# A change to a kernel

A Trainium2 kernel in raw Bass. Each change is traced through the code before it is run; then its result is given, and at the end why.

## The inputs

From the reference program:

~~~python
D_MODEL = 1024
BATCH = 1
SEQ = 256
DEPTH = 2
N_MEM = 256
HEAD_DIM = 64
MIX_WIDTH = D_MODEL
MEM_HEADS = 4
MEM_WIDTH = MEM_HEADS * HEAD_DIM
MAIN_WIDTH = MIX_WIDTH - MEM_WIDTH
SB_HEADS = MAIN_WIDTH // HEAD_DIM
CONV_WIDTH = 3
D_FF = -(-8 * D_MODEL // (3 * 256)) * 256
N_A_LAYERS = DEPTH // 2
N_B_LAYERS = DEPTH - N_A_LAYERS
BLOCK_Q = 128
EPS = 1e-6
DEPTH_2 = 1
GRID_W = 64
CTX_LEN = 256
N_MOD = 6
SGU_WIDTH = 1024
SGU_CHUNK = 128
SGU_GROUPS = 8
SGU_GROUP_DIM = SGU_WIDTH // SGU_GROUPS
GLA_HEADS = 4
GLA_KEY_DIM = D_MODEL // 2
GLA_VAL_DIM = D_MODEL
GLA_HEAD_K = GLA_KEY_DIM // GLA_HEADS
GLA_HEAD_V = GLA_VAL_DIM // GLA_HEADS
GLA_RANK = 16
GLA_GATE_NORMALIZER = 16.0
GLA_CHUNK = 64
D_FF_2 = 2816
CONV_K = 3
IN_SPLITS = (SGU_WIDTH, SGU_WIDTH, GLA_KEY_DIM, GLA_VAL_DIM, D_MODEL, D_MODEL, GLA_KEY_DIM, GLA_VAL_DIM, 2 * GLA_RANK)
D_IN = sum(IN_SPLITS)
OFF_KVG = sum(IN_SPLITS[:6])
_drawn_inputs = setup_inputs
def setup_inputs(seed=0):
    out = dict(first_inputs(seed))
    for name, value in second_inputs(seed + 1).items():
        if name != "x":
            out[name + "_2"] = value
    return out
def setup_inputs(seed=0):
    import zlib
    import numpy as np
    out = dict(_drawn_inputs(seed))
    spreads = {}
    factors = {'kv_norm': 17.176,
     'ffn_norm': 3.302,
     'mem_norm': 8.0,
     'final_norm': 2.761,
     'ctx_2': 3.027,
     'c_ctx_2': 4.365,
     'b_ada_2': 5.273,
     'sgu_ln_g_2': 26.73,
     'sgu_ln_b_2': 200.0,
     'sgu_b_2': 13.506,
     'gla_w2_2': 3.039,
     'gla_b2_2': 8.0,
     'gla_norm_g_2': 15.176,
     'ffn_conv_b_2': 64.0,
     'norm2_g_2': 5.302}
    for name, (base, spread) in spreads.items():
        noise = np.random.default_rng([zlib.crc32(name.encode()), seed]).standard_normal(out[name].shape)
        drawn = base * np.exp(spread * noise) if base else spread * noise
        out[name] = __import__('jax').numpy.asarray(drawn.astype(out[name].dtype))
    for name, factor in factors.items():
        out[name] = (out[name] * factor).astype(out[name].dtype)
    return out
~~~

## The kernel

This version passes the check below. Parts that the changes do not touch are left out, as marked.

~~~python
from contextlib import ExitStack, contextmanager
import numpy as np
import concourse.bass as bass
from concourse import mybir
P = 128
D = 1024
KC = D // P
T = 256
TT = T // P
FF = 2816
FC = FF // P
HD = 64
MAIN = 768
MC = MAIN // P
SBH = MAIN // HD
MEMH = 4
NMOD = 48
GH = 4
GCH = 64
GN = T // GCH
ROWS, COLS = 4, 64
RANK = 16
EPS = 1e-6
RING = 4
# ... lines 25 to 27 left out
ACT = mybir.ActivationFunctionType
ALU = mybir.AluOpType
AX = mybir.AxisListType.X
EN = mybir.EngineType
ENGINES = [EN.PE, EN.Activation, EN.DVE, EN.Pool, EN.SP]
FFN_SLOTS = 3 * FC
N_SLOTS = (2 * (2 + 2) + 20 + KC + FFN_SLOTS + 12 + KC + KC + FFN_SLOTS + NMOD + 13
           + 8 + 8 + 1 + 4 + 4 + 8 + 8 + 8 + 8 + 3 * KC + FFN_SLOTS)
VEC_PARTS = [("mem_norm", 8), ("mix0", 8), ("mix1", 8), ("kv", 8), ("ffn0", 8), ("ffn1", 8), ("final", 8),
             ("norm1", 8), ("norm2", 8), ("final2", 8), ("conv", 3 * MC), ("b_ada", NMOD),
             ("gla_b2", 2 * GH), ("gla_g", 8), ("fconv", 9 * FC), ("fconv_b", FC), ("c", 16)]
VEC_AT, VEC_N = {}, 0
for _name, _n in VEC_PARTS:
    VEC_AT[_name] = VEC_N
    VEC_N += _n
class Mark:
    def __init__(self, counter, n, loop):
        self.counter, self.n, self.loop = counter, n, loop
    def value(self):
        if self.loop is None:
            return self.n
        per = self.loop.per.get(self.counter, 0)
        if self.loop.open:
            return self.n + self.loop.i * per
        return self.n + (self.loop.count - 1) * per
class Counter:
    def __init__(self, sem):
        self.sem, self.n, self.loop = sem, 0, None
    def after(self, instruction):
        instruction.then_inc(self.sem, 1)
        self.n += 1
        return Mark(self, self.n, self.loop)
    def last(self):
        return Mark(self, self.n, self.loop)
class Loop:
    def __init__(self, i, count, per):
        self.i, self.count, self.per, self.open = i, count, per, True
def wait(engine, *marks):
    for m in marks:
        if m is not None:
            engine.wait_ge(m.counter.sem, m.value())
def build(nc, stream, vec, xT, memT, ctxT, sq_consts, masks, scan_mask, sgu_bc, sgu_wT, gla_w2, out):
    pe, act, dve, pool, sp = nc.tensor, nc.scalar, nc.vector, nc.gpsimd, nc.sync
    with ExitStack() as ctx:
        def sb(name, shape, dt=F32):
            return ctx.enter_context(nc.sbuf_tensor(name, shape, dt))
        def sem(name):
            return ctx.enter_context(nc.semaphore(name))
        raw = [sb(f"raw{r}", [P, D]) for r in range(RING)]
        w_hi = [sb(f"w_hi{r}", [P, D], F32R) for r in range(RING)]
        w_lo = [sb(f"w_lo{r}", [P, D], F32R) for r in range(RING)]
        X = sb("X", [P, KC, T])
        H = (sb("H_hi", [P, KC, T], F32R), sb("H_lo", [P, KC, T], F32R))
        Y = (sb("Y_hi", [P, KC, T], F32R), sb("Y_lo", [P, KC, T], F32R))
        SQ = sb("SQ", [P, KC, T])
        RS = sb("RS", [P, 2, T])
        G = (sb("G_hi", [P, T], F32R), sb("G_lo", [P, T], F32R))
        GF = sb("GF", [P, 2, T])
        consts = sb("consts", [P, 4, P])
        mask_sb = sb("mask_sb", [P, 3, P], U32)
        scan_m = sb("scan_m", [P, GH * T])
        V = sb("V", [P, VEC_N])
        MOD = sb("MOD", [P, NMOD, 2])
        GS = sb("GS", [P, 3, KC])
        CW = sb("CW", [P, KC, P], F32R)
        ROWS4 = sb("ROWS4", [4, 512])
        EPS_COL = sb("EPS_COL", [P, 1])[:]
        CSF = sb("CSF", [P, KC, 2])
        small = sb("small", [P, 64])
        W2 = sb("W2", [P, 512])
        LR = sb("LR", [P, T])
        ARENA = sb("ARENA", [P, 24832])
        def area(at, *shape):
            n = int(np.prod(shape))
            assert at + n <= 24832
            v = ARENA[:, at:at + n]
            if len(shape) == 1:
                return v
            names = "abc"[:len(shape)]
            return v.rearrange(f"p ({' '.join(names)}) -> p {' '.join(names)}",
                               **{names[i]: shape[i] for i in range(1, len(shape))})
        PS = ctx.enter_context(nc.psum_tensor("PS", [P, 8, 512], F32))
        loaded = [sem(f"loaded{r}") for r in range(RING)]
        s_first, s_second = sem("first_loads"), sem("second_loads")
        s_late = sem("late_loads")
        s_out = sem("stored")
        hi, lo, used = Counter(sem("split_hi")), Counter(sem("split_lo")), Counter(sem("slot_used"))
        cP, cA, cD, cG = (Counter(sem(f"{e}_steps")) for e in ("pe", "act", "dve", "pool"))
        counters = [hi, lo, used, cP, cA, cD, cG]
        @contextmanager
        def loop(count, slots, act_steps, dve_steps, pool_steps=0):
            per = {hi: slots, lo: slots, used: slots, cA: act_steps, cD: dve_steps,
                   cG: pool_steps}
            assert slots % RING == 0
            start = [c.n for c in counters]
            with nc.Fori(0, count, engines=ENGINES) as i:
                this = Loop(i, count, per)
                for c in counters:
                    c.loop = this
                yield i
            this.open = False
            for c, n in zip(counters, start):
                c.loop = None
                assert c.n - n == per.get(c, 0), (c.sem, c.n - n, per.get(c, 0))
                c.n = n + count * per.get(c, 0)
        def refill():
            n = hi.n
            if n >= N_SLOTS:
                return
            r, this = n % RING, hi.loop
            step = 0 if this is None else this.i * this.per[hi]
            if n >= RING:
                sp.wait_ge(lo.sem, step + (n - RING + 1))
            sp.dma_start(raw[r][:], stream[n] if this is None else
                         stream[bass.ds(step + n, 1)].rearrange("a p n -> (a p) n")).then_inc(loaded[r], 16)
            act.wait_ge(loaded[r], (0 if this is None else this.i * (16 * this.per[hi] // RING))
                        + 16 * (n // RING + 1))
            if n >= RING:
                act.wait_ge(used.sem, step + (n - RING + 1))
            m = hi.after(act.activation(w_hi[r][:], raw[r][:], ACT.Copy))
            wait(dve, m)
            lo.after(dve.tensor_tensor(w_lo[r][:], raw[r][:], w_hi[r][:], ALU.subtract))
        def slot():
            n = used.n
            pe.wait_ge(lo.sem, n + 1 + (0 if used.loop is None else used.loop.i * used.loop.per[used]))
            return n % RING
        free = {b: [] for b in range(8)}
        def claim(*banks):
            for b in banks:
                wait(pe, *free[b])
                free[b] = []
        def emptied(banks, *marks):
            for b in banks:
                free[b] = list(marks)
        def mm3(o, wh, wl, xh, xl, start, stop):
            pe.matmul(o, wh, xh, start=start, stop=False, skip_group_check=True)
            pe.matmul(o, wh, xl, start=False, stop=False, skip_group_check=True)
            return pe.matmul(o, wl, xh, start=False, stop=stop, skip_group_check=True)
        def mm(o, w, x, start=True, stop=True):
            return pe.matmul(o, w, x, start=start, stop=stop, skip_group_check=True)
        def tall_slot(o, h, ready=()):
            r = slot()
            for k in range(KC):
                if ready:
                    wait(pe, ready[k])
                w = slice(k * P, (k + 1) * P)
                last = mm3(o, w_hi[r][:, w], w_lo[r][:, w], h[0][:, k], h[1][:, k], k == 0, k == KC - 1)
            return used.after(last)
        def wide_slot(outs, h, width, part):
            r = slot()
            per = D // width
            for kk in range(per):
                k = part * per + kk
                w = slice(kk * width, (kk + 1) * width)
                for t, o in enumerate(outs):
                    tk = slice(t * P, (t + 1) * P)
                    mm(o, h[0][:, k, tk], w_hi[r][:, w], k == 0, False)
                    mm(o, h[1][:, k, tk], w_hi[r][:, w], False, False)
                    last = mm(o, h[0][:, k, tk], w_lo[r][:, w], False, k == KC - 1)
            return used.after(last)
        def gain(name, c):
            at = VEC_AT[name] + c
            return V[:, at:at + 1]
        def fence(*engines):
            for e in engines:
                wait(e, cA.last(), cD.last(), cG.last())
        def run(tasks):
            while tasks:
                try:
                    next(tasks[0])
                    return
                except StopIteration:
                    tasks.pop(0)
        def finish(tasks):
            while tasks:
                run(tasks)
        def project(count, h, evac, bg=None, ready=(), bg_steps=1):
            def one(i, straight):
                b = used.n % RING
                if straight:
                    claim(b)
                m = tall_slot(PS[:, b, 0:T], h, ready if straight and i == 0 else ())
                marks = evac(i, PS[:, b, 0:T], m)
                if straight:
                    emptied([b], *marks)
                refill()
            k0 = 0
            if count >= 2 * RING and bg is None and not ready:
                claim(0, 1, 2, 3)
                k0 = count // RING * RING
                with loop(count // RING, RING, *[RING * s for s in evac.steps]) as i:
                    for k in range(RING):
                        one(i * RING + k, False)
                emptied(range(4), cA.last(), cD.last())
            for k in range(k0, count):
                one(k, True)
                for _ in range(bg_steps):
                    run(bg)
        def project_tokens(width, h, dst, banks, bg=None, bg_steps=1):
            claim(*banks)
            for part in range(KC * width // D):
                m = wide_slot([PS[:, b, 0:width] for b in banks], h, width, part)
                if part == KC * width // D - 1:
                    wait(act, m)
                    m = cA.after(act.activation(dst, PS[:, banks[0]:banks[1] + 1, 0:width], ACT.Copy))
                    emptied(banks, m)
                refill()
                for _ in range(bg_steps):
                    run(bg)
            return m
        def at_chunk(buf, i):
            if type(i) is int:
                return buf[:, i]
            return buf[:, bass.ds(i, 1)].rearrange("p a t -> p (a t)")
        def copy_out(buf, before=None):
            def evac(i, o, m):
                wait(act, m, before)
                return [cA.after(act.activation(at_chunk(buf, i), o, ACT.Copy))]
            evac.steps = (1, 0)
            return evac
        def split(src, dst, ready, shift=None, low=None):
            wait(act, ready)
            if shift is None:
                a = cA.after(act.activation(dst[0], src, ACT.Copy))
                if low is not None:
                    wait(pool, a, ready)
                    return cG.after(pool.tensor_tensor(dst[1], src, dst[0], ALU.subtract))
                wait(dve, a, ready)
                return cD.after(dve.tensor_tensor(dst[1], src, dst[0], ALU.subtract))
            a = cA.after(act.activation(dst[0], src, ACT.Identity, bias=shift))
            wait(dve, a, ready)
            return cD.after(dve.scalar_tensor_tensor(dst[1], src, shift, dst[0], ALU.add, ALU.subtract))
        def power(dst, src, scale, m):
            wait(act, m)
            m = cA.after(act.activation(dst, src, ACT.Ln, bias=EPS_COL, scale=scale))
            wait(act, m)
            return cA.after(act.activation(dst, dst, ACT.Exp, scale=-0.5))
        def squares(src, ready, at=SQ):
            marks = []
            for c in range(0, KC, 2):
                wait(act, *(ready[c:c + 2] if type(ready) is list else [ready]))
                m = cA.after(act.activation(at[:, c:c + 2], src[:, c:c + 2], ACT.Square))
                marks += [m, m]
            return marks
        def sum_squares(marks, b=4, at=SQ):
            claim(b)
            for k in range(KC):
                wait(pe, marks[k])
                last = mm(PS[:, b, 0:T], ONES, at[:, k], k == 0, k == KC - 1)
            return cP.after(last)
        def inverse_rms(m, dst, b=4):
            m = power(dst, PS[:, b, 0:T], 1.0 / D, m)
            emptied([b], m)
            return m
        def apply_norm(src, g, rs, m_rs, dst, shift=None, via=SQ):
            wait(dve, m_rs)
            marks, outs = [], []
            for c in range(KC + 1):
                if c < KC:
                    marks.append(cD.after(dve.scalar_tensor_tensor(via[:, c], src[:, c], g(c), rs,
                                                                   ALU.mult, ALU.mult)))
                if c:
                    k = c - 1
                    outs.append(split(via[:, k], (dst[0][:, k], dst[1][:, k]), marks[k], shift and shift(k),
                                      low="pool" if shift is None and k % 2 else None))
                yield
            return outs
        def whole(task):
            while True:
                try:
                    next(task)
                except StopIteration as e:
                    return e.value
        def silu_set():
            act.preload_act_table(ACT.Silu)
        def exp_set():
            act.preload_act_table_set("natural_log_exp_and_others")
        MEM = area(0, KC, T)
        n_first = n_second = 0
        for dst, src in ((V[:], vec), (consts[:], sq_consts), (MEM, memT), (X[:], xT)):
            sp.dma_start(dst, src).then_inc(s_first, 16)
            n_first += 16
        for dst, src in ((mask_sb[:], masks), (scan_m[:], scan_mask), (W2[0:RANK, :], gla_w2[0]),
                         (W2[32:32 + RANK, :], gla_w2[1])):
            pool.dma_start(dst, src).then_inc(s_second, 16)
            n_second += 16
        IDENT, ONES, TRI, SEL = consts[:, 0], consts[:, 1], consts[:, 2], consts[0:4, 3, 0:2]
        m0 = cD.after(dve.memset(CW[:].bitcast(U32), 0))
        m1 = cD.after(dve.memset(EPS_COL, EPS))
        for e in (pe, act, dve, pool):
            e.wait_ge(s_first, n_first)
        for _ in range(RING):
            refill()
        cv = V[:, VEC_AT["c"]:VEC_AT["c"] + 16].rearrange("p (k b) -> p k b", b=2)
        m = cA.after(act.activation(CSF[:], cv, ACT.Silu))
        wait(act, m0)
        m_cw = split(CSF[:], (CW[:, :, 0:2], CW[:, :, 2:4]), m)
        def modulation(g, rows=2, cols=3):
            claim(rows)
            wait(pe, m_cw)
            for part in range(4):
                r = slot()
                for kk in range(2):
                    k = part * 2 + kk
                    w = slice(kk * 512, (kk + 1) * 512)
                    mm(PS[:, rows, :], CW[:, k], w_hi[r][:, w], k == 0, False)
                    last = mm(PS[:, rows, :], CW[:, k], w_lo[r][:, w], False, k == KC - 1)
                m = used.after(last)
                refill()
            wait(act, m)
            if mod_read:
                wait(act, mod_read[-1])
            m = cA.after(act.activation(ROWS4[0:4, :], PS[0:4, rows, :], ACT.Copy))
            emptied([rows], m)
            def turn():
                claim(cols)
                wait(pe, m)
                for i in range(4):
                    last = mm(PS[:, cols, 2 * i:2 * i + 2], ROWS4[0:4, i * P:(i + 1) * P], SEL, i == 0, True)
                t = cP.after(last)
                mod_read.append(t)
                wait(dve, t)
                at = VEC_AT["b_ada"] + 4 * g
                d = cD.after(dve.tensor_tensor(
                    MOD[:, 4 * g:4 * g + 4], PS[:, cols, 0:8].rearrange("p (c b) -> p c b", b=2),
                    V[:, at:at + 4].unsqueeze(2).to_broadcast([P, 4, 2]), ALU.add))
                emptied([cols], d)
            return turn
        mod_read = []
        KM = [area(19712 + 512 * l, 2, T) for l in range(2)]
        VM = [area(20736 + 512 * l, TT, 256) for l in range(2)]
        exp_set()
        sq = squares(MEM, None)
        turn = modulation(0, rows=0, cols=1)
        turn()
        m_rs = inverse_rms(sum_squares(sq), RS[:, 0])
        mem_ready = apply_norm(MEM, lambda c: gain("mem_norm", c), RS[:, 0], m_rs, Y)
        mem_ready = whole(mem_ready)
        turn = modulation(1, rows=2, cols=3)
        def first_norm():
            nonlocal h_ready
            wait(act, cD.last(), cG.last())
            sq = squares(X, None)
            yield
            s = sum_squares(sq, 5)
            yield
            m_rs = inverse_rms(s, RS[:, 1], 5)
            yield
            h_ready = yield from apply_norm(X, lambda c: gain("mix0", c), RS[:, 1], m_rs, H)
        h_ready = None
        bg = [first_norm()]
        for l in range(2):
            project(2, Y, copy_out(KM[l]), bg, mem_ready if l == 0 else (), bg_steps=2)
            if l == 0:
                turn()
            m_vm = project_tokens(256, Y, VM[l], (6, 7), bg, bg_steps=2)
        finish(bg)
        def memory_attention(q, l, EX, PT, ready, bs, os, dst):
            wait(pe, ready)
            claim(*bs)
            for h in range(MEMH):
                c, o = h // 2, HD * (h % 2)
                for t in range(TT):
                    last = mm(PS[:, bs[h], t * T:(t + 1) * T], q[o:o + HD, c, t * P:(t + 1) * P],
# ... lines 392 to 431 left out
            for h in range(MEMH):
# ... lines 433 to 437 left out
                if h % 2:
                    m = cP.after(last)
                    yield
                    m = split(PS[:, os[c], 0:T], (dst[0][:, MC + c], dst[1][:, MC + c]), m)
                    emptied([os[c]], m)
                    y_ready[MC + c] = m
            yield
        y_ready = [None] * KC
        def down(ready, first=False, final=False):
            r = slot()
            wait(pe, ready)
            for c in range(KC):
                w = slice(c * P, (c + 1) * P)
                last = mm3(PS[:, 4 + c // 2, (c % 2) * T:(c % 2 + 1) * T], w_hi[r][:, w], w_lo[r][:, w],
                           G[0][:], G[1][:], first and c % 2 == 0, final)
            return used.after(last)
        def hidden(d, after_down=None):
            wait(act, after_down)
            split(GF[:, 1], (G[0][:], G[1][:]), d)
        JB = 4
        def ffn(pair, ready, steps, last_loops=0, bg=None):
# ... lines 459 to 464 left out
            hidden(pair(1, 1, before, ()), down(before, first=True))
            refill()
            run(bg)
            loops = (FC - 2) // JB - last_loops
            with loop(loops, 3 * JB, JB * steps[0], JB * steps[1], JB * steps[2]) as i:
                for k in range(JB):
                    before = cD.last()
                    hidden(pair(i * JB + (2 + k), k % 2, before, ()), down(before))
                    refill()
            for j in range(2 + JB * loops, FC):
                before = cD.last()
                hidden(pair(j, j % 2, before, ()), down(before))
                refill()
            m = down(cD.last(), final=True)
            emptied(range(4), cA.last(), cD.last())
            refill()
            return m
        def swiglu_pair(j, parity, before, ready):
            gb, ub = 2 * parity, 2 * parity + 1
            m = tall_slot(PS[:, gb, 0:T], H, ready)
            wait(act, m, before)
            a = cA.after(act.activation(GF[:, 0], PS[:, gb, 0:T], ACT.Silu))
            refill()
            m = tall_slot(PS[:, ub, 0:T], H)
            wait(dve, m, a, before)
            d = cD.after(dve.tensor_tensor(GF[:, 1], PS[:, ub, 0:T], GF[:, 0], ALU.mult))
            refill()
            return d
        def add_down(m, scale=None):
# ... lines 494 to 508 left out
        class Residual:
            def __init__(self, scale=None):
                self.scale, self.squares = scale, []
            def __call__(self, i, o, m):
                wait(dve, m)
                if self.scale is None:
                    d = cD.after(dve.tensor_tensor(X[:, i], o, X[:, i], ALU.add))
                else:
                    d = cD.after(dve.scalar_tensor_tensor(X[:, i], o, self.scale(i), X[:, i],
                                                          ALU.mult, ALU.add))
                wait(act, d)
                self.squares.append(cA.after(act.activation(SQ[:, i], X[:, i], ACT.Square)))
                return [d]
            def sums(self):
                claim(4)
                for k in range(KC):
                    yield
                    wait(pe, self.squares[k])
                    last = mm(PS[:, 4, 0:T], ONES, SQ[:, k], k == 0, k == KC - 1)
                self.mark = cP.after(last)
        def output_projection(y, ready, scale=None):
            fence(act)
            res = Residual(scale)
            bg = [res.sums()]
            project(KC, y, res, bg, ready)
            finish(bg)
            return res.mark
        QP = area(0, 2, T)
        CG = area(1024, MC, T)
        CU = area(5120, MC, T + 2)
        CV = area(6784, MC, T)
        m_pad = cD.after(dve.memset(CU[:, :, 0:2], 0.0))
        conv_ready = [None] * MC
        def tap3(t, c):
            at = VEC_AT["conv"] + t * MC + c
            return V[:, at:at + 1]
# ... lines 545 to 559 left out
        def keep_c(i, o, m):
            wait(act, m)
            c_ready.append(cA.after(act.activation(CG[:, i], o, ACT.Copy)))
            return [c_ready[-1]]
        def gate_b(i, o, m):
            wait(dve, m, conv_ready[i])
            d = cD.after(dve.tensor_tensor(CV[:, i], o, CV[:, i], ALU.mult))
            y_ready[i] = split(CV[:, i], (Y[0][:, i], Y[1][:, i]), d)
            return [d]
        fence(act)
        project(2, H, copy_out(QP), None, h_ready)
        bg = [memory_attention(QP, 0, area(8448, 8, T), area(10496, 4, 512), cA.last(),
                               (4, 5, 6, 7), (4, 5), Y)]
# ... lines 573 to 577 left out
        m_rs = inverse_rms(s, RS[:, 0])
# ... lines 579 to 583 left out
        KS = area(21760, MC, T)
        VS = area(23296, TT, MAIN)
# ... lines 586 to 588 left out
        sq = squares(X, x_ready)
        turn = modulation(3)
        s = sum_squares(sq)
        m_rs = inverse_rms(s, RS[:, 0])
# ... lines 593 to 595 left out
        def kv_norm():
            nonlocal kv_ready
            fence(dve)
            kv_ready = yield from apply_norm(X, lambda c: gain("kv", c), RS[:, 0], m_rs, Y)
        turn()
        fence(act)
        kv_ready = None
        bg = [kv_norm()]
        project(2, H, copy_out(QB1[:, MC:KC]), bg, h_ready, bg_steps=2)
        bg.append(memory_attention(QB1[:, MC:KC], 1, area(11392, 8, T), area(13440, 4, 512), cA.last(),
                                   (4, 5, 6, 7), (4, 5), H))
        project(MC, H, copy_out(QB1), bg, bg_steps=2)
        m_q = cA.last()
        NB = 3 * P
        HG = 2
        NG = SBH // HG
        IN_FLIGHT = 3
        ZS = area(2048, IN_FLIGHT * HG, NB)
        LN = area(4352, IN_FLIGHT * HG, NB)
        AM = area(6656, SBH, NB)
        FMASK = area(11264, P)
        causal = mask_sb[:, 0]
        def in_flight(g):
            g = g % IN_FLIGHT
            return slice(g * HG, (g + 1) * HG)
# ... lines 621 to 679 left out
        def stick_breaking():
            fence(dve)
            dve.wait_ge(s_second, n_second)
            m = cD.after(dve.memset(AM.bitcast(U32), 0))
            m = cD.after(dve.tensor_copy(FMASK, causal))
# ... lines 685 to 704 left out
        def stick_output():
            for c in range(MC):
                b = 4 + c // 2
                if c % 2 == 0:
                    claim(b)
                wait(pe, am[c * 2 // HG])
                for i in range(2):
                    h, o = 2 * c + i, HD * i
                    ot = PS[o:o + HD, b, (c % 2) * T:(c % 2 + 1) * T]
                    mm(ot, VS[:, 0, h * HD:(h + 1) * HD], AM[:, h, 0:T], c % 2 == 0, False)
                    last = mm(ot[:, P:T], VS[:, 1, h * HD:(h + 1) * HD], AM[:, h, T:NB], False, True)
                m = cP.after(last)
                if c % 2:
                    y = (H[0][:, c - 1:c + 1], H[1][:, c - 1:c + 1])
                    m = split(PS[:, b].rearrange("p (c t) -> p c t", c=2), y, m)
                    emptied([b], m)
                    y_ready[c - 1] = y_ready[c] = m
                yield
        k_marks = []
        def keep_k(i, o, m):
            wait(act, m)
            k_marks.append(cA.after(act.activation(KS[:, i], o, ACT.Copy)))
            return [k_marks[-1]]
        bg.append(stick_breaking())
        project(MC, Y, keep_k, bg, kv_ready, bg_steps=2)
        project_tokens(512, Y, VS[:, :, 0:512], (0, 1), bg, 2)
        m_v = project_tokens(256, Y, VS[:, :, 512:768], (2, 3), bg, 2)
        finish(bg)
        wait(pe, m_v)
        bg = [stick_output()]
        finish(bg)
        s = output_projection(H, y_ready)
        CTX = area(4096, KC, T)
        n_late = 0
        fence(sp)
        BC = area(20736, 3, D)
        WS = area(23808, KC, P)
        for dst, src in ((CTX, ctxT), (BC, sgu_bc), (WS, sgu_wT)):
            sp.dma_start(dst, src).then_inc(s_late, 16)
            n_late += 16
        m_rs = inverse_rms(s, RS[:, 0])
        turn = modulation(5)
        ready = whole(apply_norm(X, lambda c: gain("ffn1", c), RS[:, 0], m_rs, H))
        turn()
        SH1, SC1, G1, SH2, SC2, G2 = (lambda c, b=0, k=k: MOD[:, 8 * k + c, b:b + 1] for k in range(6))
        def scaled_gain(i, k, b, name):
            at = VEC_AT[name]
            wait(dve, cD.last())
            return cD.after(dve.scalar_tensor_tensor(GS[:, i], MOD[:, 8 * k:8 * k + 8, b], 1.0,
                                                     V[:, at:at + 8], ALU.add, ALU.mult))
        scaled_gain(0, 1, 1, "norm1")
        m_gs = scaled_gain(1, 1, 0, "norm1")
        CSQ = area(6144, KC, T)
        for e in (act, dve):
            e.wait_ge(s_late, n_late)
        wait(act, m_gs)
        sq = squares(CTX, None, CSQ)
        s = sum_squares(sq, 5, CSQ)
        m_rs = inverse_rms(s, RS[:, 1], 5)
        wait(dve, m_gs)
        ctx_ready = whole(apply_norm(CTX, lambda c: GS[:, 0, c:c + 1], RS[:, 1], m_rs, Y,
                                     lambda c: SH1(c, 1), CSQ))
        silu_set()
        m_down = ffn(swiglu_pair, ready, (2, 2, 0))
        exp_set()
        UB, VSB = area(0, KC, T), area(2048, TT, D)
        RB, GA = area(4096, KC, T), area(6144, KC, T)
        GB = area(8192, KC, T)
        KB, QB, VB = area(10240, GH, T), area(11264, GH, T), area(12288, TT, D)
        QD = area(14336, 2, GH, T)
        KI, KD = area(0, 2, GH, T), area(2048, 2, GH, T)
        CKI, CKD = area(6144, 2, GH, T), area(8192, 2, GH, T)
        ST = [area(at, 2 * GH, 256) for at in (16384, 18432, 0, 10240)]
        SC = KD
        LA = SQ[:].rearrange("p (d h) t -> p d h t", d=2)
        KDT = SQ[:].rearrange("p c (a t) -> p (c a) t", a=2)
        def flat(ap):
            return ap.rearrange("p h t -> p (h t)")
        def lr_out(i, o, m):
            wait(act, m)
            return [cA.after(act.activation(LR[:], o, ACT.Copy))]
        def values(h, bg, steps=1):
            project_tokens(512, h, VB[:, :, 0:512], (0, 1), bg, steps)
            return project_tokens(512, h, VB[:, :, 512:1024], (2, 3), bg, steps)
        def block1_end():
            nonlocal h_ready
            x_ready = add_down(m_down)
            wait(act, *x_ready)
            sq = squares(X, x_ready)
            yield
            s = sum_squares(sq)
            yield
            m_rs = inverse_rms(s, RS[:, 0])
            wait(dve, m_rs)
            marks = []
            for c in range(KC):
                marks.append(cD.after(dve.scalar_tensor_tensor(X[:, c], X[:, c], gain("final", c), RS[:, 0],
                                                               ALU.mult, ALU.mult)))
                if c % 2:
                    yield
            sq = squares(X, marks)
            yield
            s = sum_squares(sq)
            yield
            m_rs = inverse_rms(s, RS[:, 1])
            h_ready = yield from apply_norm(X, lambda c: GS[:, 1, c:c + 1], RS[:, 1], m_rs, H,
                                            lambda c: SH1(c))
        bg = [block1_end()]
        run(bg)
        project(1, Y, lr_out, bg, bg_steps=2)
        m_lr = cA.last()
        project(GH, Y, copy_out(KB), bg, bg_steps=2)
        m_kb = cA.last()
        m_vb = values(Y, bg, 2)
# ... lines 819 to 865 left out
        def context_states():
            fence(act)
            fence(dve)
            m = yield from log_decays(CKI, m_lr)
            wait(dve, m)
            for d in range(2):
                for hh in range(GH):
                    src, dst = CKI[:, d, hh], LA[:, d, hh]
                    if d:
                        src, dst = src[:, ::-1], dst[:, ::-1]
                    m = cD.after(dve.tensor_tensor_scan(dst, ONES[:, 0:1].to_broadcast([P, T]), src, 0.0,
                                                        ALU.mult, ALU.add))
                yield
# ... lines 879 to 907 left out
        bg = [context_states()]
# ... lines 909 to 913 left out
        def spatial_gating():
# ... lines 915 to 945 left out
            wait(pe, m)
            pe.wait_ge(s_late, n_late)
            for c in range(KC):
                b = 4 + c // 2
# ... lines 950 to 972 left out
        bg = [spatial_gating()]
# ... lines 974 to 981 left out
        DEC = small[:, 32:64].rearrange("p (d h n) -> p d h n", d=2, h=GH)
        def linear_attention():
            fence(act)
            fence(dve)
            pool.wait_ge(s_second, n_second)
            m = yield from log_decays(KI, m_lr)
            for d in range(2):
                wait(dve, m)
                src, dst = flat(KI[:, d]), flat(LA[:, d])
                if d:
                    src, dst = src[:, ::-1], dst[:, ::-1]
                m_la = cD.after(dve.tensor_tensor_scan(dst, scan_m[:], src, 0.0, ALU.mult, ALU.add))
                yield
            kds = []
# ... lines 996 to 1021 left out
            wait(dve, m_t)
            m0 = cD.after(dve.memset(SC.bitcast(U32), 0))
            wait(pe, m_qk)
            SCF = SC.rearrange("p d h (t c) -> p d (h t) c", t=TT)
            for d in range(2):
# ... lines 1027 to 1032 left out
                m = cP.after(last)
                wait(dve, m, m0)
                m_sc = cD.after(dve.copy_predicated(
                    SCF[:, d], mask_sb[:, 1 + d].unsqueeze(1).to_broadcast([P, 8, P]),
# ... lines 1037 to 1098 left out
                              vc == 0, vc == 1)
                if hh % 2:
                    m = cP.after(last)
                    m = power(RS4[:, hh - 1:hh + 1], PS[:, b].rearrange("p (h t) -> p h t", h=2), 1.0 / 256, m)
                    emptied([b], m)
                    yield
            m_rs4 = m
            mr = cA.after(act.activation(RB[:, 0:4], RB[:, 0:4], ACT.Silu))
            mr = cA.after(act.activation(RB[:, 4:8], RB[:, 4:8], ACT.Silu))
            yield
            wait(dve, m_rs4, mr)
            for c in range(KC):
                hh, vc = c // 2, c % 2
                m = cD.after(dve.scalar_tensor_tensor(SQ[:, c], PS[:, 4 + hh, vc * T:(vc + 1) * T],
                                                      gain("gla_g", c), RS4[:, hh], ALU.mult, ALU.mult))
                emptied([4 + hh], m)
                wait(dve, m)
                m = cD.after(dve.tensor_tensor(SQ[:, c], SQ[:, c], RB[:, c], ALU.mult))
                ob_ready.append(split(SQ[:, c], (H[0][:, c], H[1][:, c]), m))
                yield
        states, ob_ready, head_bank = [None], [], 3
        bg = [linear_attention()]
        project(KC, H, copy_out(RB), bg)
        project(KC, H, copy_out(GA), bg)
        m_ga = cA.last()
        project(KC, H, copy_out(GB), bg)
        m_gb = cA.last()
        wait(act, m_gb)
        finish(bg)
        turn = modulation(6)
        sg = cA.after(act.activation(GA, GA, ACT.Sigmoid))
        sgb = cA.after(act.activation(GB, GB, ACT.Sigmoid))
        exp_set()
        turn()
        def branch_a(i, o, m):
            wait(dve, m, sg)
            return [cD.after(dve.tensor_tensor(GA[:, i], o, GA[:, i], ALU.mult))]
        def branch_b(i, o, m):
            wait(dve, m, sgb)
            d = cD.after(dve.tensor_tensor(GB[:, i], o, GB[:, i], ALU.mult))
            wait(dve, d, m_a)
            e = cD.after(dve.tensor_tensor(GB[:, i], GA[:, i], GB[:, i], ALU.add))
            y_ready[i] = split(GB[:, i], (Y[0][:, i], Y[1][:, i]), e)
            return [d]
        project(KC, Y, branch_a, [], y_ready)
        m_a = cD.last()
        project(KC, H, branch_b, [], ob_ready)
        s = output_projection(Y, y_ready, scale=lambda c: G1(c))
        m_rs = inverse_rms(s, RS[:, 0])
        for g in (7, 8, 9):
            turn = modulation(g)
            turn()
        scaled_gain(2, 4, 0, "norm2")
        wait(dve, cD.last())
        wait(act, cD.last())
        ready = whole(apply_norm(X, lambda c: GS[:, 2, c:c + 1], RS[:, 0], m_rs, H, lambda c: SH2(c)))
        for g in (10, 11):
            turn = modulation(g)
            turn()
        IMG = area(0, ROWS + 2, COLS + 2)
        ACC = area(512, 2, ROWS, COLS)
        fence(dve)
        cD.after(dve.memset(IMG, 0.0))
        act.preload_act_table(ACT.Gelu)
        def column(name, j):
            at = VEC_AT[name]
            return V[:, at + j:at + j + 1] if type(j) is int else V[:, bass.ds(j + at, 1)]
        def tap(t, j):
            return column("fconv", j + t * FC)
        def conv_pair(j, parity, before, ready):
# ... lines 1169 to 1179 left out
            for n, t in enumerate((1, 2, 3, 5, 6, 7, 8)):
# ... lines 1181 to 1183 left out
                d[k] = cD.after(dve.scalar_tensor_tensor(ACC[:, k], IMG[:, r0:r0 + ROWS, c0:c0 + COLS],
                                                         tap(t, j), ACC[:, k], ALU.mult, ALU.add))
            wait(pool, *d)
            g = cG.after(pool.tensor_tensor(ACC[:, 0], ACC[:, 0], ACC[:, 1], ALU.add))
            wait(act, g)
            a = cA.after(act.activation(GF[:, 0], ACC[:, 0].rearrange("p r c -> p (r c)"), ACT.Gelu))
            refill()
            m = tall_slot(PS[:, vb, 0:T], H)
            wait(dve, m, a)
            d = cD.after(dve.tensor_tensor(GF[:, 1], PS[:, vb, 0:T], GF[:, 0], ALU.mult))
            refill()
            return d
        m = ffn(conv_pair, ready, (5, 9, 1), last_loops=1)
        exp_set()
        x_ready = add_down(m, scale=lambda c: G2(c))
        assert used.n == hi.n == N_SLOTS, (used.n, hi.n, N_SLOTS)
        s = sum_squares(squares(X, x_ready))
        m_rs = inverse_rms(s, RS[:, 0])
        wait(dve, m_rs)
        OUT = area(0, KC, T)
        for c in range(KC):
            m = cD.after(dve.scalar_tensor_tensor(OUT[:, c], X[:, c], gain("final2", c), RS[:, 0],
                                                  ALU.mult, ALU.mult))
            if c % 4 == 3:
                wait(sp, m)
                sp.dma_start(out[:, c - 3:c + 1], OUT[:, c - 3:c + 1]).then_inc(s_out, 16)
        sp.wait_ge(s_out, 2 * 16)
def _tall(w, first, count):
    return w[:, first * P:(first + count) * P].reshape(KC, P, count, P).transpose(2, 1, 0, 3).reshape(count, P, D)
def _wide(w, first, width):
    per = D // width
    return w[:, first:first + width].reshape(KC // per, per, P, width).transpose(0, 2, 1, 3) \
        .reshape(KC // per, P, D)
def _ffn(gate, up, down):
    g, u, d = _tall(gate, 0, FC), _tall(up, 0, FC), down.reshape(FC, P, D)
    parts = [g[0:1], u[0:1]]
    for j in range(1, FC):
        parts += [g[j:j + 1], u[j:j + 1], d[j - 1:j]]
    return parts + [d[FC - 1:]]
def _fm(a):
    return np.ascontiguousarray(a.T.reshape(-1, P, a.shape[0]).transpose(1, 0, 2))
def _cols(v):
    v = v.reshape(-1, v.shape[-1])
    return v.reshape(v.shape[0], -1, P).transpose(2, 0, 1).reshape(P, -1)
def layout(i):
    w_ada = i["w_ada_2"][0]
    ada = [_wide(w_ada, g * 512, 512) for g in range(NMOD // 4)]
    a_in, w_in, kv, b_in = i["a_in"][0], i["w_in_2"][0], i["w_kv_shared"], i["b_in"][0]
    at = np.cumsum([0, 8, 8, 4, 8, 8, 8, 4, 8])
    u, vs, q, r, ga, gb, k, v, lr_at = (int(a) for a in at)
    wlr = np.zeros((D, P), np.float32)
    wlr[:, 0:RANK] = w_in[:, lr_at * P:lr_at * P + RANK]
    wlr[:, 32:32 + RANK] = w_in[:, lr_at * P + RANK:lr_at * P + 2 * RANK]
    lr = _tall(wlr, 0, 1)
    mkv = i["w_mem_kv"]
    values = [_wide(w_in, v * P, 512), _wide(w_in, v * P + 512, 512)]
    up = i["ffn_w_up_2"][0]
    parts = [ada[0], ada[1]]
    for l in range(2):
        parts += [_tall(mkv[l], 0, 2), _wide(mkv[l], 256, 256)]
    parts += [_tall(a_in, 18, 2), _tall(a_in, 6, 12), _tall(a_in, 0, 6), _tall(i["w_o"][0], 0, KC), ada[2]]
    parts += _ffn(i["w_gate"][0], i["w_up"][0], i["w_down"][0])
    parts += [ada[3], ada[4], _tall(b_in, MC, 2), _tall(b_in, 0, MC), _tall(kv, 0, MC), _wide(kv, MAIN, 512),
              _wide(kv, MAIN + 512, 256), _tall(i["w_o"][1], 0, KC), ada[5]]
    parts += _ffn(i["w_gate"][1], i["w_up"][1], i["w_down"][1])
    parts += [lr, _tall(w_in, k, 4)] + values
    parts += [_tall(w_in, u, 8), _wide(w_in, vs * P, 512), _wide(w_in, vs * P + 512, 512)]
    parts += [lr, _tall(w_in, k, 4), _tall(w_in, q, 4)] + values
    parts += [_tall(w_in, r, 24), ada[6]]
    parts += [_tall(i[n][0], 0, KC) for n in ("w_br_a_2", "w_br_b_2", "w_o_2")]
    parts += ada[7:]
    parts += _ffn(up[:, :FF], up[:, FF:], i["ffn_w_down_2"][0])
    stream = np.concatenate(parts)
    assert stream.shape == (N_SLOTS, P, D), stream.shape
    c2 = np.stack([i["c_2"][0], i["c_ctx_2"]])
    vec = {
        "mem_norm": _cols(i["mem_norm"]), "mix0": _cols(i["mix_norm"][0]), "mix1": _cols(i["mix_norm"][1]),
        "kv": _cols(i["kv_norm"]), "ffn0": _cols(i["ffn_norm"][0]), "ffn1": _cols(i["ffn_norm"][1]),
        "final": _cols(i["final_norm"]), "norm1": _cols(i["norm1_g_2"]), "norm2": _cols(i["norm2_g_2"]),
        "final2": _cols(i["final_norm_g_2"]), "conv": _cols(i["conv_w"][0]), "b_ada": _cols(i["b_ada_2"]),
        "gla_b2": _cols(i["gla_b2_2"][0]), "gla_g": _cols(i["gla_norm_g_2"]),
        "fconv": _cols(i["ffn_conv_w_2"][0].reshape(9, FF)), "fconv_b": _cols(i["ffn_conv_b_2"]),
        "c": c2.reshape(2, KC, P).transpose(2, 1, 0).reshape(P, 16),
    }
    vec = np.ascontiguousarray(np.concatenate([vec[n] for n, _ in VEC_PARTS], axis=1))
    a, b = np.arange(P)[:, None], np.arange(P)[None, :]
    consts = np.stack([a == b, a + b >= 0, a >= b, a % 2 == b], axis=1).astype(np.float32)
    same = a // GCH == b // GCH
    masks = np.stack([a < b, same & (a <= b), same & (a >= b)], axis=1).astype(np.uint32)
    scan = np.broadcast_to((np.arange(GH * T) % GCH != 0).astype(np.float32), (P, GH * T)).copy()
    bc = np.stack([i["sgu_ln_g_2"][0], i["sgu_ln_b_2"][0], i["sgu_b_2"][0].reshape(D)])
    w2 = i["gla_w2_2"][0]
    return {
        "stream": stream, "vec": vec, "xT": _fm(i["x"][0]), "memT": _fm(i["mem"][0]), "ctxT": _fm(i["ctx_2"][0]),
        "sq_consts": consts, "masks": masks, "scan_mask": scan,
        "sgu_bc": np.ascontiguousarray(np.broadcast_to(bc, (P, 3, D))),
        "sgu_wT": np.ascontiguousarray(i["sgu_w_2"][0].transpose(2, 0, 1)),
        "gla_w2": np.ascontiguousarray(w2),
    }
def kernel(**inputs):
    import concourse.bacc as bacc
    from concourse.bass_utils import run_bass_kernel_spmd
    arrays = layout({k: np.asarray(v) for k, v in inputs.items()})
    nc = bacc.Bacc("TRN2", target_bir_lowering=False, num_devices=1, dynamic_dma_scratch_size=1024)
    args = [nc.dram_tensor(k, a.shape, mybir.dt.from_np(a.dtype), kind="ExternalInput").ap()
            for k, a in arrays.items()]
    out = nc.dram_tensor("outT", (P, KC, T), F32, kind="ExternalOutput").ap()
    build(nc, *args, out)
    r = run_bass_kernel_spmd(nc, [arrays], core_ids=[0])
    got = r.results[0]["outT"]
    return np.ascontiguousarray(got.transpose(2, 1, 0).reshape(1, T, D))
~~~

## The check

Each version is built for the chip and then run in the instruction-level simulator with its race detector on. The run must end, and the outputs must be finite and agree with the reference within bounds. A version can fail by a data race, a semaphore race, a deadlock, NaN or inf, wrong values, a read of memory that it has not written, or a refusal by the build. The simulator fills memory that was never written with NaN and refuses most reads of bytes that still belong to an earlier tile. The race detector takes semaphore waits and drains, with what follows from them, as order. Queue order serves between TensorE's matmuls and transposes, except in the row-tile case below; on another engine it does not order a compute instruction's write after an earlier compute instruction's read, whatever the distance. It also counts as data races, when nothing orders them, two engines on one PSUM bank and 32-partition quadrant, reads included; two matmuls from different row tiles of one tiling mode into one bank and quadrant; and two Pool instructions in which different Q7 cores both read or both write the same 16 partitions, the cores being counted from each operand's start partition. A wait on an engine's compute instruction covers its earlier compute instructions. Most reads of SBUF or PSUM bytes last written under another tensor's name are refused, padding included.

## Change 1, to the kernel above

~~~diff
--- before.py
+++ after.py
@@ -108,7 +108,7 @@
                                **{names[i]: shape[i] for i in range(1, len(shape))})
         PS = ctx.enter_context(nc.psum_tensor("PS", [P, 8, 512], F32))
         loaded = [sem(f"loaded{r}") for r in range(RING)]
-        s_first, s_second = sem("first_loads"), sem("second_loads")
+        s_mem, s_x, s_first, s_second = sem("mem_load"), sem("x_load"), sem("first_loads"), sem("second_loads")
         s_late = sem("late_loads")
         s_out = sem("stored")
         hi, lo, used = Counter(sem("split_hi")), Counter(sem("split_lo")), Counter(sem("slot_used"))
@@ -303,10 +303,10 @@
         def exp_set():
             act.preload_act_table_set("natural_log_exp_and_others")
         MEM = area(0, KC, T)
-        n_first = n_second = 0
-        for dst, src in ((V[:], vec), (consts[:], sq_consts), (MEM, memT), (X[:], xT)):
-            sp.dma_start(dst, src).then_inc(s_first, 16)
-            n_first += 16
+        n_second = 0
+        sp.dma_start(V[:], vec).then_inc(s_first, 16)
+        sp.dma_start(MEM, memT).then_inc(s_mem, 16)
+        sp.dma_start(consts[:], sq_consts).then_inc(s_first, 16)
         for dst, src in ((mask_sb[:], masks), (scan_m[:], scan_mask), (W2[0:RANK, :], gla_w2[0]),
                          (W2[32:32 + RANK, :], gla_w2[1])):
             pool.dma_start(dst, src).then_inc(s_second, 16)
@@ -314,14 +314,19 @@
         IDENT, ONES, TRI, SEL = consts[:, 0], consts[:, 1], consts[:, 2], consts[0:4, 3, 0:2]
         m0 = cD.after(dve.memset(CW[:].bitcast(U32), 0))
         m1 = cD.after(dve.memset(EPS_COL, EPS))
+        silu_set()
         for e in (pe, act, dve, pool):
-            e.wait_ge(s_first, n_first)
+            e.wait_ge(s_first, 2 * 16)
+        cv = V[:, VEC_AT["c"]:VEC_AT["c"] + 16].rearrange("p (k b) -> p k b", b=2)
+        m = cA.after(act.activation(CSF[:], cv, ACT.Silu))
+        wait(act, m0, m1)
+        m_cw = split(CSF[:], (CW[:, :, 0:2], CW[:, :, 2:4]), m)
+        exp_set()
+        act.wait_ge(s_mem, 16)
+        sq = squares(MEM, None)
         for _ in range(RING):
             refill()
-        cv = V[:, VEC_AT["c"]:VEC_AT["c"] + 16].rearrange("p (k b) -> p k b", b=2)
-        m = cA.after(act.activation(CSF[:], cv, ACT.Silu))
-        wait(act, m0)
-        m_cw = split(CSF[:], (CW[:, :, 0:2], CW[:, :, 2:4]), m)
+        sp.dma_start(X[:], xT).then_inc(s_x, 16)
         def modulation(g, rows=2, cols=3):
             claim(rows)
             wait(pe, m_cw)
@@ -356,17 +361,20 @@
         mod_read = []
         KM = [area(19712 + 512 * l, 2, T) for l in range(2)]
         VM = [area(20736 + 512 * l, TT, 256) for l in range(2)]
-        exp_set()
-        sq = squares(MEM, None)
+        s = sum_squares(sq)
+        m_rs = inverse_rms(s, RS[:, 0])
         turn = modulation(0, rows=0, cols=1)
         turn()
-        m_rs = inverse_rms(sum_squares(sq), RS[:, 0])
+        dve.wait_ge(s_mem, 16)
+        pool.wait_ge(s_mem, 16)
         mem_ready = apply_norm(MEM, lambda c: gain("mem_norm", c), RS[:, 0], m_rs, Y)
         mem_ready = whole(mem_ready)
         turn = modulation(1, rows=2, cols=3)
         def first_norm():
             nonlocal h_ready
             wait(act, cD.last(), cG.last())
+            act.wait_ge(s_x, 16)
+            dve.wait_ge(s_x, 16)
             sq = squares(X, None)
             yield
             s = sum_squares(sq, 5)
@@ -733,15 +741,15 @@
         wait(pe, m_v)
         bg = [stick_output()]
         finish(bg)
-        s = output_projection(H, y_ready)
         CTX = area(4096, KC, T)
         n_late = 0
-        fence(sp)
+        fence(act)
         BC = area(20736, 3, D)
         WS = area(23808, KC, P)
         for dst, src in ((CTX, ctxT), (BC, sgu_bc), (WS, sgu_wT)):
-            sp.dma_start(dst, src).then_inc(s_late, 16)
+            act.dma_start(dst, src).then_inc(s_late, 16)
             n_late += 16
+        s = output_projection(H, y_ready)
         m_rs = inverse_rms(s, RS[:, 0])
         turn = modulation(5)
         ready = whole(apply_norm(X, lambda c: gain("ffn1", c), RS[:, 0], m_rs, H))
@@ -1117,22 +1125,25 @@
                 ob_ready.append(split(SQ[:, c], (H[0][:, c], H[1][:, c]), m))
                 yield
         states, ob_ready, head_bank = [None], [], 3
+        def branch_a(i, o, m):
+            wait(dve, m, sg)
+            return [cD.after(dve.tensor_tensor(GA[:, i], o, GA[:, i], ALU.mult))]
         bg = [linear_attention()]
         project(KC, H, copy_out(RB), bg)
         project(KC, H, copy_out(GA), bg)
-        m_ga = cA.last()
+        wait(act, cA.last())
+        sg = cA.after(act.activation(GA, GA, ACT.Sigmoid))
+        exp_set()
         project(KC, H, copy_out(GB), bg)
         m_gb = cA.last()
-        wait(act, m_gb)
+        project(KC, Y, branch_a, bg, y_ready)
+        m_a = cD.last()
         finish(bg)
         turn = modulation(6)
-        sg = cA.after(act.activation(GA, GA, ACT.Sigmoid))
+        wait(act, m_gb)
         sgb = cA.after(act.activation(GB, GB, ACT.Sigmoid))
         exp_set()
         turn()
-        def branch_a(i, o, m):
-            wait(dve, m, sg)
-            return [cD.after(dve.tensor_tensor(GA[:, i], o, GA[:, i], ALU.mult))]
         def branch_b(i, o, m):
             wait(dve, m, sgb)
             d = cD.after(dve.tensor_tensor(GB[:, i], o, GB[:, i], ALU.mult))
@@ -1140,8 +1151,6 @@
             e = cD.after(dve.tensor_tensor(GB[:, i], GA[:, i], GB[:, i], ALU.add))
             y_ready[i] = split(GB[:, i], (Y[0][:, i], Y[1][:, i]), e)
             return [d]
-        project(KC, Y, branch_a, [], y_ready)
-        m_a = cD.last()
         project(KC, H, branch_b, [], ob_ready)
         s = output_projection(Y, y_ready, scale=lambda c: G1(c))
         m_rs = inverse_rms(s, RS[:, 0])
@@ -1249,8 +1258,8 @@
     parts += [lr, _tall(w_in, k, 4)] + values
     parts += [_tall(w_in, u, 8), _wide(w_in, vs * P, 512), _wide(w_in, vs * P + 512, 512)]
     parts += [lr, _tall(w_in, k, 4), _tall(w_in, q, 4)] + values
-    parts += [_tall(w_in, r, 24), ada[6]]
-    parts += [_tall(i[n][0], 0, KC) for n in ("w_br_a_2", "w_br_b_2", "w_o_2")]
+    parts += [_tall(w_in, r, 24), _tall(i["w_br_a_2"][0], 0, KC), ada[6]]
+    parts += [_tall(i[n][0], 0, KC) for n in ("w_br_b_2", "w_o_2")]
     parts += ada[7:]
     parts += _ffn(up[:, :FF], up[:, FF:], i["ffn_w_down_2"][0])
     stream = np.concatenate(parts)
~~~

### Trace

1. Hunks in order.
 - Semaphores: `s_mem` and `s_x` are added; `s_first` remains.
 - Opening loads: V and consts count on `s_first`, MEM on `s_mem`.
 - Start: `silu_set()` is added. The Silu of `CSF`, the `CW` split and `squares(MEM)` move before the four `refill()` calls. The X load is queued after them.
 - Memory norm: `sum_squares` (bank 4) and `inverse_rms` move before `modulation(0)`. DVE and Pool wait on `s_mem`; `first_norm` waits on `s_x`.
 - Late loads: CTX, BC and WS move before `output_projection`, from SP to the ACT queue, with `fence(act)` for `fence(sp)`.
 - GLA: the sigmoid of GA comes before the GB projection, `branch_a` runs beside `linear_attention`, and `wait(act, m_gb)` moves after `finish(bg)`.
 - Layout: `w_br_a_2` goes before `ada[6]`.

2. Can the first waits pass early? V and consts add 16 each and every engine waits for `2 * 16`, the full sum. MEM has its own semaphore. The Trainium skill says that only the full increment of a DMA means landed data, and that mixed partial counts can mislead; here 32 needs both complete. No intermediate value is used.

3. Does every MEM reader wait? ACT has `act.wait_ge(s_mem, 16)` before `squares(MEM, None)`. DVE has its own before `apply_norm(MEM, ...)`. Pool reads only `via` = SQ and waits for DVE's mark and ACT's. PE reads SQ, after each square's mark. Covered.

4. Does every X reader wait? The first readers are `squares(X, None)` on ACT and `apply_norm(X, ...)` on DVE, both inside `first_norm`, where both engines wait for `s_x` at 16 on the first `run(bg)`. Later X accesses are on the same two engines, behind those waits. On SP the X load follows refills n = 0 to 3, none of which executes `sp.wait_ge(lo.sem, ...)` because n < RING. It therefore cannot be stuck behind a consumer.

5. `CW` and `EPS_COL`. `wait(act, m0, m1)` precedes the write of `CW[:, :, 0:2]`. The DVE write of columns 2:4 waits on that ACT mark, so it is behind memset m0 as well. `EPS_COL` is read by the Ln in `power`, on ACT, which has waited for m1. Moving `inverse_rms` forward loses nothing there.

6. Could the start deadlock? ACT order: Silu, Copy into CW, squares, refills 0 to 3, Ln, Exp, then refills 4 to 7. Ln waits on PE's sum of squares, which needs only `sq` and consts. Refill 4 on ACT needs `used >= 1`, from modulation's first part; that needs `lo >= 1` and `m_cw`, both from earlier ACT and DVE work. Each wait points back in trace order. SQ is rewritten by DVE in `apply_norm` after `m_rs`, which follows PE's reads of SQ. Bank 4 is claimed and then released by the mark of `power`.

7. Late loads: bytes. CTX covers ARENA 4096 to 6144, BC 20736 to 23808, WS 23808 to 24832. Earlier tenants: CU 5120 to 6668, ZS 2048 to 4352, LN 4352 to 6656, VM 20736 to 21760, KS 21760 to 23296, VS 23296 to 24832. VS was read by PE in `stick_output` just before. Does `fence(act)`, which has no cP mark, cover those reads? At c = 5, `m = cP.after(last)`, then `split(...)` makes ACT wait on m, and DVE wait on ACT and m, giving a cD mark. `cD.last()` is that mark, since `finish(bg)` has emptied the task. PE's reads of VS for c = 0 to 5, and older ones of KS and VM, come before it. LN's users in `stick_scores` and `stick_weights` are left out, but all three compute counters are fenced.

8. Does `output_projection` use these bytes? It reads H, slots and X, and writes X, SQ and PSUM. No ARENA bytes appear. A DMA from ACT is a hardware-generated one, legal for a plain copy. Counts: 3 × 16 = 48 = `n_late`; ACT and DVE wait before CTX is used, and PE waits before WS. The dropped SP fence guarded only these loads: refill has its own `lo` wait and the stores have `wait(sp, m)`.

9. Slot order. Uses: RB, GA, GB (24 slots), branch_a (8), `modulation(6)` (4), branch_b, w_o. Stream: `_tall(w_in, r, 24)`, w_br_a (8), ada[6] (4), w_br_b, w_o. They agree, and the total is unchanged. The shift is 4 slots, so bank numbers modulo RING are the same.

10. Same-engine order on ACT. RB and GA are written by `copy_out` on ACT. `wait(act, cA.last())` after the GA projection covers both, so the sigmoid of GA and the later Silu of RB are behind their writes, provided the Silu step falls after the 16th. GB's sigmoid still has `wait(act, m_gb)` in front. In the old text the wait stood after 24 steps; whether some ACT step from 25 on leaned on it lies in left-out lines of `linear_attention`. The printed successors take their own marks: `power` waits m and its own Ln, and `split` waits m.

11. H: `linear_attention` writes H at its end while projections may be queued. Steps 25 to 32 run beside `branch_a`, whose operand is Y. The GB projection's last PE read of H is waited on by ACT's last `copy_out`, so ACT's later write of `H[0]` is ordered, and DVE's write of `H[1]` waits on that ACT mark. An H write at step 23 or earlier would have been wrong before too, so the added span touches only Y reads.

12. Banks. `branch_a` rotates banks 0 to 3, with `claim` and `emptied` each time since bg is not None. Does the task hold one of these banks across a yield? `head_bank` is 3. In the printed tail, the pair ends with `power(...)`, `emptied([b], m)`, `yield`; the yield is inside `if hh % 2`, after the release. The claim itself is in left-out lines. Output banks `4 + hh` are outside the rotation. A hidden hold of bank 3 past a yield in steps 25 to 32 would now collide, but no printed line shows one.

13. Values in `branch_a`. `sg` is assigned before the first call, and `wait(dve, m, sg)` orders GA's in-place multiply. Y was finished by spatial gating with marks in `y_ready`; the printed tail of `linear_attention` writes RS4, SQ, RB and H, not Y or GA. `m_a = cD.last()` is taken after the project, so it covers all eight multiplies and `branch_b` waits on it. `finish(bg)` precedes `branch_b`, so `ob_ready` is full.

14. Weighing. Printed lines order every moved access. The riskiest new access is the ACT-queue load over VS, closed by the split's cD mark inside `fence(act)`. The remaining doubt is bank use in the hidden part of `linear_attention` beside `branch_a`. If that fails, a PSUM race would be met first. The forecast is a pass.

Verdict before the run: it passes the check (chance of passing: 77 in 100).

### Result

The version passed the check.

## Why change 1 passed

A near version failed with a data race:

~~~text
RaceCondition: Single-core race (core 0)
READ(EPS_COL) without proper synchronization with prior op WRITE(EPS_COL) which is DVE instruction #2, but this READ is only synchronized with DVE instructions through #1.
Prior Instruction I-57 : DVE Memset out=[dt.float32@EPS_COL_set:[[1, 128], [1, 1]]] mode=Const constant=897988541  update:S[dve_steps]++1
Current Instruction I-114 : ACT Activation wait:S[pe_steps]>=1 out=[dt.float32@RS_set:[[512, 128], [1, 256]]] in=[dt.float32@PS_set+2048:[[4096, 128], [1, 256]], dt.float32@EPS_COL_set:[[1, 128], [1, 1]], 0.0009765625, 0] func=ActivationFunctionType.Ln  update:S[act_steps]++1
~~~

From that version to this one:

~~~diff
--- before.py
+++ after.py
@@ -320,5 +320,5 @@
         cv = V[:, VEC_AT["c"]:VEC_AT["c"] + 16].rearrange("p (k b) -> p k b", b=2)
         m = cA.after(act.activation(CSF[:], cv, ACT.Silu))
-        wait(act, m0)
+        wait(act, m0, m1)
         m_cw = split(CSF[:], (CW[:, :, 0:2], CW[:, :, 2:4]), m)
         exp_set()
~~~

`inverse_rms(s, RS[:, 0])` now runs before `modulation(0, rows=0, cols=1)`, and its Ln on ACT reads `EPS_COL`, which DVE writes as `m1`. In the kernel before the change the order came indirectly. ACT waited on `used` in `modulation` before the Ln. PE reaches `used` only after `slot()` has waited on `lo`, and `lo` is raised by DVE work issued after both memsets.

Ahead of that modulation the path is gone. `sum_squares` waits only for ACT marks, and refills 0 to 3 make ACT wait only on `loaded`. The one direct link left is `wait(act, m0, m1)`, which makes ACT wait for the second memset. The stated rule of the check decides it: a wait on an engine's compute instruction covers its earlier compute instructions, not later ones.

The near version has `wait(act, m0)`. Its message says this: the Ln, I-114, waits `S[pe_steps]>=1`, reads `EPS_COL_set`, and is synchronized with DVE "only" through #1, while the writer, I-57, is DVE instruction #2. `m1` supplies exactly that missing step. What a chip would do without it is not run.

The trace in hindsight. The forecast was right. Step 5 decided it, with `wait(act, m0, m1)`.

False words:
- Step 2: "every engine waits for `2 * 16`". The loop names four: pe, act, dve, pool; SP does not wait.
- Step 3: "Pool reads only `via` = SQ". It also reads `dst[0]`, the high half of Y.
- Step 7: "all three compute counters are fenced". There are four, and `fence(act)` leaves out `cP`, as the step itself says earlier.

Step 5's "Moving `inverse_rms` forward loses nothing there" is loose rather than false: the move drops the order through `lo` and `used`, and the wait on `m1` that the step names replaces it.

Step 14 named the load over VS as riskiest; the near run shows the EPS read was the tight one.

Steps 7, 10, 12 and 13 rested partly on left-out lines, step 13 for who finishes Y. The pass settles these doubts, bank 3 among them, for the simulator only.

To carry over. When a reader is moved ahead of the work whose semaphore chain ordered it behind another engine's write, list every wait it passed through and check that the reader is still ordered behind that write, for example by a wait on that writer's own mark or a later compute mark of its engine, direct or through another engine's waits, not only on an earlier one.
